# A change to a kernel

A Trainium2 kernel in raw Bass. Each change is traced through the code before it is run; then its result is given, and at the end why.

## The inputs

From the reference program:

~~~python
D_MODEL = 1024
BATCH = 1
SEQ = 2048
DEPTH = 1
DEC_BATCH = 8
DEC_SEQ = 1
PAST_LEN = 16384
PAGE_SIZE = 128
ML_HEADS = 4
ML_DK = D_MODEL // 8
ML_DV = D_MODEL // 8
ML_WIDTH = ML_HEADS * ML_DV
ML_QK_WIDTH = ML_HEADS * ML_DK
ML_CHUNK = 128
CM_HEADS = 4
CM_HEAD_DIM = D_MODEL // 8
CM_WIDTH = CM_HEADS * CM_HEAD_DIM
CM_CHUNK = 128
MIX_WIDTH = ML_WIDTH + CM_WIDTH
IN_SIZES = (ML_QK_WIDTH, ML_QK_WIDTH, ML_WIDTH, ML_WIDTH, ML_HEADS, ML_HEADS, CM_WIDTH, CM_WIDTH)
N_IN = sum(IN_SIZES)
D_FF = -(-8 * D_MODEL // (3 * 256)) * 256
N_MOD = 6
EPS = 1e-6
kernel_name = "hybrid_mlstm_chunkmlp_decode_step"
_drawn_inputs = setup_inputs
def setup_inputs(seed: int = 0) -> dict:
    key = jax.random.key(seed)
    ks = jax.random.split(key, 24)
    f = jnp.float32
    nrm = lambda k_, s: jax.random.normal(k_, s, f)
    inp = {}
    inp['x_prompt'] = nrm(ks[0], (BATCH, SEQ, D_MODEL))
    inp['x_sample'] = nrm(ks[1], (DEC_BATCH, DEC_SEQ, D_MODEL))
    inp['c_prompt'] = nrm(ks[2], (BATCH, D_MODEL))
    inp['c_sample'] = nrm(ks[3], (DEC_BATCH, D_MODEL))
    inp['state_mlstm_C'] = 0.5 * nrm(ks[4], (DEPTH, DEC_BATCH, ML_HEADS, ML_DV, ML_DK))
    inp['state_mlstm_n'] = 0.5 * nrm(ks[5], (DEPTH, DEC_BATCH, ML_HEADS, ML_DK))
    inp['state_mlstm_m'] = nrm(ks[6], (DEPTH, DEC_BATCH, ML_HEADS))
    inp['w_ada'] = nrm(ks[7], (DEPTH, D_MODEL, N_MOD * D_MODEL)) * D_MODEL ** -0.5
    inp['b_ada'] = 0.02 * nrm(ks[8], (DEPTH, N_MOD * D_MODEL))
    inp['g_norm1'] = 1.0 + 0.05 * nrm(ks[9], (DEPTH, D_MODEL))
    inp['w_in'] = nrm(ks[10], (DEPTH, D_MODEL, N_IN)) * D_MODEL ** -0.5
    f_bias = jnp.broadcast_to(jnp.linspace(3.0, 6.0, ML_HEADS, dtype=f), (DEPTH, ML_HEADS))
    i_bias = 0.1 * nrm(ks[11], (DEPTH, ML_HEADS))
    inp['b_gate'] = jnp.concatenate([i_bias, f_bias + 0.05 * nrm(ks[12], (DEPTH, ML_HEADS))], axis=-1)
    inp['g_mlstm_head'] = 1.0 + 0.05 * nrm(ks[13], (DEPTH, ML_HEADS, ML_DV))
    inp['ln_v_g'] = 1.0 + 0.05 * nrm(ks[14], (DEPTH, CM_HEADS, CM_HEAD_DIM))
    inp['ln_v_b'] = 0.02 * nrm(ks[15], (DEPTH, CM_HEADS, CM_HEAD_DIM))
    inp['w_s'] = nrm(ks[16], (DEPTH, CM_HEADS, CM_CHUNK, CM_CHUNK)) * CM_CHUNK ** -0.5
    inp['b_s'] = 1.0 + 0.1 * nrm(ks[17], (DEPTH, CM_HEADS, CM_CHUNK))
    inp['w_out'] = nrm(ks[18], (DEPTH, MIX_WIDTH, D_MODEL)) * MIX_WIDTH ** -0.5
    inp['g_norm2'] = 1.0 + 0.05 * nrm(ks[19], (DEPTH, D_MODEL))
    inp['w_gate_up'] = nrm(ks[20], (DEPTH, D_MODEL, 2 * D_FF)) * D_MODEL ** -0.5
    inp['w_down'] = nrm(ks[21], (DEPTH, D_FF, D_MODEL)) * D_FF ** -0.5
    inp['g_final'] = 1.0 + 0.05 * nrm(ks[22], (D_MODEL,))
    return inp
def setup_inputs(seed=0):
    import zlib
    import numpy as np
    out = dict(_drawn_inputs(seed))
    spreads = {}
    factors = {'g_mlstm_head': 4.37, 'ln_v_b': 2.856}
    for name, (base, spread) in spreads.items():
        noise = np.random.default_rng([zlib.crc32(name.encode()), seed]).standard_normal(out[name].shape)
        drawn = base * np.exp(spread * noise) if base else spread * noise
        out[name] = __import__('jax').numpy.asarray(drawn.astype(out[name].dtype))
    for name, factor in factors.items():
        out[name] = (out[name] * factor).astype(out[name].dtype)
    return out
~~~

## The kernel

This version passes the check below. Parts that the changes do not touch are left out, as marked.

~~~python
from contextlib import ExitStack
import concourse.bass as bass
from concourse import mybir
F32 = mybir.dt.float32
F32R = mybir.dt.float32r
BF16 = mybir.dt.bfloat16
ALU = mybir.AluOpType
ACT = mybir.ActivationFunctionType
AX = mybir.AxisListType
P = 128
D = 1024
KT = D // P
SEQ = 2048
BLK = 512
NBLK = SEQ // BLK
TT = BLK // P
# ... lines 17 to 23 left out
DFF = 2816
FT = DFF // P
# ... lines 26 to 37 left out
S_DOWN = S_UP + 2 * FT
OUT_Q = KT // 2
DOWN_Q = FT // 2
N_DOWN = 2 * DOWN_Q
QM = FT // 2
HB = BLK // 2
PIECES = ((0, 4), (4, 8), (8, QM))
SEVEN_K = ((0, 2), (2, 4), (4, 6), (6, 8), (8, 9), (9, QM))
# ... lines 46 to 55 stand in the diff
       20, "CMS", "CU0", 21, "CU1", "ML", 22, "CU2", 23, "CU3"]
SAMPLES = {2: ("SG", "SV"), 3: ("SW",), 4: ("SD",), 6: ("SC",), 7: ("C0", "C1"), 8: ("C2", "C3"),
# ... lines 58 to 61 left out
N_ADA = NMOD * D // BLK
# ... lines 63 to 65 left out
N_TH_IN = 7
# ... lines 67 to 70 left out
    def __init__(self, sem, per=0, before=0):
        self.sem, self.per, self.before = sem, per, before
    def at(self, blk, n):
        return blk * self.per + (self.before + n)
def hybrid_step(nc, x_prompt, x_sample, c_prompt, c_sample, state_C, state_n, state_m, w_ada, b_ada,
# ... lines 76 to 79 left out
    with ctx:
        base = 16896
        def place(name, shape, dt, at):
            return nc.alloc_sbuf_tensor_at(name, shape, dt, offset=base + at)
# ... lines 84 to 95 left out
        xn = place("xn", [P, KT, TT, P], F32, HL)
# ... lines 97 to 99 left out
        x_sb, X = new("x_sb", [P, TT, D], F32)
        x1, X1 = new("x1", [P, TT, D], F32)
        work, WK = new("work", [P, 4, BLK], F32)
# ... lines 103 to 105 left out
        raw2, _ = new("raw2", [P, KT, P], F32)
        kb = 1024
# ... lines 108 to 122 left out
        quad = place("quad", [P, QM, 4, HB], F32, U)
        part = place("part", [P, QM, 4, HB], F32R, U + 44 * kb)
# ... lines 125 to 135 stand in the diff
        vg = place("vg", [P, H, PN], F32, X1 + 4 * kb)
        k_tm = place("k_tm", [P, H, P], F32, X1 + 6 * kb + 128)
        col = place("col", [P, TT, P], F32, X1 + 8 * kb + 128)
        RT = place("RT", [P, BLK], F32, X1 + 10 * kb + 128)
        R1 = place("R1", [P, BLK], F32, X1 + 12 * kb + 128)
        CN, _ = new("CN", [P, H, PN], F32)
# ... lines 142 to 151 left out
        ident, _ = new("ident", [P, P], F32)
# ... lines 153 to 169 left out
        WD, _ = new("WD", [P, TT, H], F32)
        dd, _ = new("dd", [P, 4, H], F32)
        SS, _ = new("SS", [P, TT, H], F32)
# ... lines 173 to 175 left out
        MV, _ = new("MV", [P, TT, H, 2], F32)
# ... lines 177 to 229 left out
        for n, w in (("g", 8), ("pg", 8), ("bg", 8), ("nA", 4), ("e", 4), ("l", 4), ("lf", 4), ("mi", 4), ("m", 4),
                     ("m0", 4), ("em", 4), ("qk", 4), ("nq", 4), ("den", 4), ("den2", 4), ("quant", 16),
# ... lines 232 to 236 left out
        assert base + top[0] <= 229344, top[0]
        gt1 = place("gt1", [P, D], F32, U)
# ... lines 239 to 245 stand in the diff
        T = bank[2:4]
        SP_, EP_, N1, N2 = bank[4:8]
        def two_banks(first, step):
            return banks[:, first:first + step + 1:step, 0:2 * PN].rearrange("p b (h e) -> p b h e", e=PN)
        PV, QC, KV = two_banks(4, 2), two_banks(5, 2), two_banks(2, 1)
        s_gu = N1[:, 0:FT * 2 * NB].rearrange("p (i u b) -> p i u b", u=2, b=NB)
# ... lines 252 to 254 left out
        NT_BANK = [SP_, EP_, N1, N2]
        FIRST_NORM_BANK = [EP_, G[0], SP_, N1, N2, T[0], G[1], T[1]]
        UP_NORM_BANK = [G[0], SP_, EP_, N1, N2, T[0], T[1], G[1]]
        OUT_BANK = [G[0], T[0], T[1], G[1]]
        DOWN_BANK = [T[0], T[1], G[0], G[1]]
        SEVEN_BANK = {P1: T, P2: T, P5: G, P6: (N1, N2), P7: T, P3: G, P4: T}
        sems = {}
        def sem(name):
            if name not in sems:
                sems[name] = ctx.enter_context(nc.semaphore(name))
            return sems[name]
# ... lines 266 to 285 left out
        def signal(name, per, before=0):
            return Signal(sem(name), per, before)
        raw_in = [signal(f"raw_in{i}", 16 * (S_DOWN // 2 + 1)) for i in range(2)]
        sev_in = [signal(f"sev_in{i}", 16 * (NSEV // 3 - (i < 2))) for i in range(3)]
# ... lines 290 to 296 stand in the diff
        lo_done = signal("lo_done", NSLAB)
        slab_used = signal("slab_used", NSLAB, 1)
        evac = signal("evac", N_WIN + FT, 1)
        silu_done = signal("silu_done", FT, 1)
        gated = signal("gated", FT, 1)
        act_hi_done = signal("act_hi_done", FT)
        act_ready = signal("act_ready", FT)
        tile_ps = signal("tile_ps", 2 * (TT - 1))
# ... lines 305 to 311 stand in the diff
        ms = signal("ms", TT + 2, 1)
# ... lines 313 to 318 left out
        h32 = signal("h32", 2 * KT, KT)
# ... lines 320 to 364 left out
        def sev_product(n):
            prod, w = divmod(n, len(SEVEN_K))
            return prod, SEVEN_K[w], w == 0, w == len(SEVEN_K) - 1
        def sev_end(prod):
            return S_DOWN + len(SEVEN_K) * (prod + 1)
# ... lines 370 to 382 stand in the diff
        ada_v = w_ada[0].rearrange("(k p) n -> p k n", p=P)
# ... lines 384 to 388 left out
        down_v = w_down[0].rearrange("(k p) n -> p k n", p=P)
# ... lines 390 to 409 left out
        def _(sp):
            sp.dma_start(xs[0:NB, :], c_sample).then_inc(sem("c_in"), 16)
            sp.dma_start(xs[NB:R, :], c_prompt).then_inc(sem("cp_in"), 16)
            sp.dma_start(mod0[:, :], b_ada[:, 0:N_ADA0 * BLK].broadcast_to([R, N_ADA0 * BLK]))\
# ... lines 414 to 416 left out
            def load(blk, s, src, nk):
                if blk is not None:
                    sp.wait_ge(lo_done.sem, lo_done.at(blk, s - 1))
                sp.dma_start(raw[:, s % 2, 0:nk, :], src).then_inc(raw_in[s % 2].sem, 16)
# ... lines 421 to 427 stand in the diff
                if n < 2:
                    sp.wait_ge(lo_done.sem, lo_done.at(blk, S_DOWN + n - 1))
                    done = raw_in[n]
                else:
# ... lines 432 to 442 stand in the diff
                sp.dma_start(pairs(raw, s % 2), view[:, 2 * q:2 * q + 2, j * BLK:(j + 1) * BLK])\
                    .then_inc(raw_in[s % 2].sem, 16)
            def gate_row(done, dst, n, c0, c1):
                sp.dma_start(dst, gate_rows[n:n + 1, c0:c1].broadcast_to([P, c1 - c0])).then_inc(done.sem, 16)
            load_in(None, 0)
            load_in(None, 1)
            def sample_loads(s):
                if s == 3:
                    sp.wait_ge(sem("proj_out"), 16 * N_TH_IN)
                    for dst, src in ((proj[:, 0:GATE0], proj_rows[:, 0:GATE0]), (proj[:, GATE0:], proj_rows[:, U0:]),
                                     (sm["pg"][:, :], proj_rows[:, GATE0:U0])):
                        sp.dma_start(dst, src).then_inc(sem("proj_in"), 16)
                    for dst, src, single in ((sm["bg"][:, :], b_gate.broadcast_to([NB, 2 * H]), False),
# ... lines 456 to 459 left out
                        sp.dma_start(dst, src, allow_slow_non_contiguous=single).then_inc(sem("state_in"), 16)
                if s == 6:
                    sp.wait_ge(*once("vo_ps"))
                    for i, src in enumerate((ln_g, ln_b)):
                        sp.dma_start(lnrow[:, i, :], src.rearrange("o h e -> o (h e)").broadcast_to([NB, HW]))                            .then_inc(sem("srow_in"), 16)
# ... lines 465 to 473 left out
            def window_loads(blk, last=False):
                for s in range(2, N_WIN):
# ... lines 476 to 481 left out
                    if s == MAX_ROWS_AT + 1:
                        sp.wait_ge(max_out.sem, max_out.at(blk, 16))
                        for c in range(TT):
                            sp.dma_start(decay[:, c], max_rows[:, c * P:(c + 1) * P].unsqueeze(0)
                                         .broadcast_to([P, H, P])).then_inc(decay_in.sem, 16)
            def sp_block(blk):
                window_loads(blk)
                for n in range(N_OUT):
                    j, q = divmod(n, OUT_Q)
                    load_pair(blk, S_OUT + n, out_v, q, j)
                    if n == 0:
# ... lines 493 to 513 stand in the diff
                    sp.dma_start(raw[:, s, :, :], in_v[:, :, c:c + P]).then_inc(raw_in[s].sem, 16)
            def sp_last(blk):
# ... lines 516 to 524 left out
                for n in range(N_OUT):
                    j, q = divmod(n, OUT_Q)
                    load_pair(S_OUT + n, out_v, q, j)
                    if n == 0:
                        sp.wait_ge(sem("gates_out"), 64)
                        sp.wait_ge(b_done.sem, b_done.at(blk, TT))
                        gate_row(gt1_in, gt1[:, :], 0, 0, D)
                        sp.wait_ge(out_read.sem, out_read.at(blk, 0))
# ... lines 533 to 538 left out
                for n in range(N_DOWN):
                    j, q = divmod(n, DOWN_Q)
                    load_pair(S_DOWN + n, down_v, q, j)
                    if n == DOWN_Q + 4:
                        sp.wait_ge(out_read.sem, out_read.at(blk, 3 * TT))
# ... lines 544 to 548 left out
            for i in range(TT):
                sp.wait_ge(sem("y_row"), i + 1)
                sp.wait_ge(y_left.sem, y_left.at(NBLK - 1, i + 1))
                sp.dma_start(y_last[:, i, :], x1[:, i, :]).then_inc(sem("y_rows_out"), 16)
            sp.wait_ge(sem("y_rows_out"), 16 * TT)
        @block.gpsimd
        def _(pool):
            pool.memset(half[:, :], -0.5).then_inc(sem("z_ident"), 1)
            pool.memset(ident[:, :], 0.0).then_inc(sem("z_ident"), 1)
# ... lines 558 to 567 left out
            def power(done, out, src, width, rows):
                pool.tensor_tensor(out, src, half[0:rows, 0:width], ALU.pow).then_inc(done, 1)
# ... lines 570 to 572 left out
            def root(blk, n):
                pool.wait_ge(ms.sem, ms.at(blk, MEANS[n]))
                power(rs.sem, rrt[:, :], msq[:, :], TT, P)
            def tile_root(blk, i):
                pool.wait_ge(ms.sem, ms.at(blk, i + 1))
                t = i % TT
                power(rs.sem, rrt[:, t:t + 1], msq[:, t:t + 1], 1, P)
            pool.sem_inc(x1_free.sem, 1)
# ... lines 581 to 587 left out
            for m, ts in ((0, (4, 5)), (1, (10, 11))):
                for t in ts:
                    pool.wait_ge(thin_ev.sem, thin_ev.at(0, t + 1))
                    pool.dma_start(gate_rows[m:m + 1, t % 2 * BLK:(t % 2 + 1) * BLK], mod_rows(t)[NB:R, :])\
                        .then_inc(sem("gates_out"), 16)
# ... lines 593 to 610 left out
            def samples_mixing():
# ... lines 612 to 624 left out
                pool.tensor_tensor(by_head(lnrow[:, 0, :]), by_head(q8), each_head(sm["bs0"][:, :]), ALU.add).then_inc(done, 1)
# ... lines 626 to 676 stand in the diff
                    samples_state()
# ... lines 678 to 708 left out
                    state_out()
# ... lines 710 to 724 stand in the diff
                        pool.tensor_tensor(x1[:, i, 0:BLK], x1[:, i, 0:BLK], g_fin[:, 0:BLK], ALU.mult)\
# ... lines 726 to 731 left out
                else:
# ... lines 733 to 737 left out
                    pool.sem_inc(x1_free.sem, 1)
# ... lines 739 to 754 left out
        def _(act):
            def fetch(name, dst, src, single=False):
                act.dma_start(dst, src, allow_slow_non_contiguous=single).then_inc(sem(name), 16)
# ... lines 758 to 768 left out
            def squares(blk, n, x_tiles, c0=0, c1=D, part=0, rows=range(TT)):
                if n >= 0:
                    act.wait_ge(ms.sem, ms.at(blk, MEANS[n - 1]))
                before = {-1: -TT, 0: 0, 1: 2 * TT, 2: 3 * TT}[n] + part * TT
                for i in rows:
                    if n >= 0 or i > 0:
                        act.wait_ge(squared.sem, squared.at(blk, before + i))
                    act.activation((up_junk if n == 0 else junk)[:, c0:c1], x_tiles[:, i, c0:c1], ACT.Square,
                                   accum_out=ssum[:, part, i:i + 1]).then_inc(squared.sem, 1)
# ... lines 778 to 781 left out
            def load_ada(t):
                act.wait_ge(thin_used.sem, max(t - 1, N_ADA0))
                act.dma_start(thin_stage(t), ada_v[:, :, t * BLK:(t + 1) * BLK]).then_inc(thin_in[t % 4].sem, 16)
                if t >= N_ADA0 + 4:
                    act.wait_ge(sem("modT_ps"), t - 6)
                    act.wait_ge(sem("gates_out"), 32)
# ... lines 788 to 842 left out
            def split_hi_seven(blk, n):
                (m0, m1), (src, dst, _) = sev_product(n)[1], sev_slot(n)
# ... lines 845 to 851 stand in the diff
                act.wait_ge(raw_in[s].sem, raw_in[s].at(blk, 16 * (S_DOWN // 2 + 2)))
                act.wait_ge(slab_used.sem, slab_used.at(blk, NSLAB - 2 + s))
                act.activation(w_hi[:, s], raw[:, s], ACT.Copy).then_inc(hi_done.sem, 1)
            def first_product_out(blk):
                act.wait_ge(gated.sem, gated.at(blk, FT))
                for i in range(2):
                    if i == 0:
                        act.wait_ge(prod_ps.sem, prod_ps.at(blk, 1))
                    else:
                        act.wait_ge(slab_used.sem, slab_used.at(blk, sev_end(P1)))
                    act.activation(work[:, 2 + i], SEVEN_BANK[P1][i], ACT.Copy).then_inc(u_set.sem, 1)
# ... lines 863 to 869 stand in the diff
            def scale_right(blk, rows):
                act.wait_ge(rs.sem, rs.at(blk, MEANS[1]))
                for i in rows:
                    act.activation(xn[:, KT // 2:KT, i, :],
                                   x_sb[:, i, BLK:D].rearrange("p (k e) -> p k e", e=P), ACT.Copy,
                                   scale=rrt[:, i:i + 1]).then_inc(right_scaled.sem, 1)
# ... lines 876 to 882 stand in the diff
            def mix_slab(blk, s):
# ... lines 884 to 921 left out
            def act_block(blk, last, first=False):
                for step in PRE + MIX:
                    if isinstance(step, int):
                        if first and step == N_WIN // 2:
                            act.wait_ge(sem("gates_out"), 64)
# ... lines 927 to 1014 left out
                for n in range(0 if last else NSEV):
# ... lines 1016 to 1021 left out
                    prod, w = divmod(n, len(SEVEN_K))
# ... lines 1023 to 1077 left out
        def _(ve):
# ... lines 1079 to 1081 left out
            def link(ins):
                at["n"] += 1
                ins.then_inc(chain.sem, 1)
                if at["blk"] is None:
                    ve.wait_ge(chain.sem, at["n"])
                else:
                    ve.wait_ge(chain.sem, chain.at(at["blk"], at["n"]))
# ... lines 1089 to 1155 left out
            def thin_in_rows(t):
# ... lines 1157 to 1160 left out
                row = thin_rows(t)[:, 0:n]
# ... lines 1162 to 1171 left out
            def middle_columns():
                ve.wait_ge(sem("modT_ps"), 7)
                ps = turned(SP_, 2, 5)
# ... lines 1175 to 1439 left out
            def out_tiles(blk, j):
# ... lines 1441 to 1444 left out
                for i in range(TT):
                    tile_ready(blk, 0, j, i, S_OUT + (j + 1) * OUT_Q)
                    link(ve.tensor_tensor(x1[:, i, cols], OUT_BANK[i][:, :], gt1[:, cols], ALU.mult))
                    ve.sem_inc(out_read.sem, 1)
                    ve.tensor_tensor(x1[:, i, cols], x1[:, i, cols], x_sb[:, i, cols], ALU.add)\
                        .then_inc(zadd.sem, 1)
# ... lines 1451 to 1454 left out
            def down_tiles(blk, j, ending=False):
                cols = slice(j * BLK, (j + 1) * BLK)
                ve.wait_ge(gt2_in.sem, gt2_in.at(blk, 16 * (j + 1)))
                if ending:
                    ve.wait_ge(sem("s_read"), N_OUT + 2 * FT + N_DOWN)
                    ve.tensor_copy(s_ev[:, :], SP_[:, :]).then_inc(sem("s_evict"), 1)
                    left_mean(blk, 3 * TT)
                for i in range(TT):
                    tile_ready(blk, 1, j, i, S_DOWN + (j + 1) * DOWN_Q)
                    ve.wait_ge(zadd.sem, zadd.at(blk, (2 + j) * TT + i))
                    link(ve.tensor_tensor(work[:, 0], DOWN_BANK[i][:, :], work[:, 1], ALU.mult))
                    ve.sem_inc(out_read.sem, 1)
                    ve.tensor_tensor(x1[:, i, cols], x1[:, i, cols], work[:, 0], ALU.add)\
                        .then_inc(zadd.sem, 1)
# ... lines 1469 to 1476 left out
            def split_lo_seven(blk, n):
                (m0, m1), (src, hi, lo) = sev_product(n)[1], sev_slot(n)
                ve.wait_ge(hi_done.sem, hi_done.at(blk, S_DOWN + n + 1))
                src, hi, lo = (sev_flat(t, m1 - m0) for t in (src, hi, lo))
                ve.tensor_tensor(lo, src, hi.bitcast(F32), ALU.subtract).then_inc(lo_done.sem, 1)
            def product_ready(blk, prod, i):
                if i == 0:
# ... lines 1484 to 1504 stand in the diff
                    ve.wait_ge(u_set.sem, u_set.at(blk, i + 1))
                    ve.tensor_tensor(work[:, 2 + i], work[:, 2 + i], SEVEN_BANK[P6][i], ALU.add).then_inc(sev_read.sem, 1)
                for i in range(2):
# ... lines 1508 to 1519 stand in the diff
                    rows_11(blk)
                elif n == sev_end(P6) - S_DOWN:
# ... lines 1522 to 1533 stand in the diff
                    ve.scalar_tensor_tensor(out=x1[:, i, BLK:D], in0=x1[:, i, BLK:D], scalar=rrt[:, i:i + 1],
                                            in1=g_fin[:, BLK:D], op0=ALU.mult, op1=ALU.mult).then_inc(sem("y_row"), 1)
# ... lines 1536 to 1557 left out
            def sample_residual(ps, turned, gate, src, out):
                ve.wait_ge(sem("s_turn"), turned)
                ps = ps[:, 0:KT * NB].rearrange("p (k b) -> p k b", b=NB)
# ... lines 1561 to 1563 left out
            def sample_mean(n):
                ve.wait_ge(sem("s_sum_ps"), n)
                ps = EP_[:, KT * NB:] if n == 1 else N2
# ... lines 1567 to 1588 left out
            def ve_block(blk, last, first=False):
# ... lines 1590 to 1660 left out
                def gate_tile(i, m=None, kappa=0):
                    split_lo(blk, S_UP + 1, j=i * 2)
# ... lines 1663 to 1668 stand in the diff
                        out = quad[:, bass.ds(m, 1), kappa::2, :].rearrange("p o t e -> p (o t) e")
                        ve.tensor_tensor(out, both(work[:, 2]), both(G[1][:, :]), ALU.mult).then_inc(gated.sem, 1)
                        ve.wait_ge(act_hi_done.sem, act_hi_done.at(blk, 1) + i)
# ... lines 1672 to 1677 stand in the diff
                    ve.tensor_tensor(act_lo[:, bass.ds(i, 1), :], work[:, 3:4, :],
                                     act_hi[:, bass.ds(i, 1), :].bitcast(F32), ALU.subtract)\
                        .then_inc(act_ready.sem, 1)
                if first:
                    for i in range(2 * N_TH_IN):
                        gate_tile(i, i // 2, i % 2)
                        if i % 2 == 1 and i > 1:
                            thin_in_rows(TH_IN + i // 2 - 1)
                    thin_in_rows(TH_IN + N_TH_IN - 1)
                if last:
# ... lines 1688 to 1696 stand in the diff
                    ve.tensor_copy(C_end[:, :, :], heads(EP_))
# ... lines 1698 to 1708 left out
                for n in range(NSEV + 1):
                    seven_out(blk, n)
                    if n + 2 < NSEV:
# ... lines 1712 to 1717 stand in the diff
                            .then_inc(ms.sem, 1)
                    if n == LEFT_AT:
                        scale_left(blk)
                    norm_tiles(blk, 1, NORM_AFTER.get(n - 1, ()))
# ... lines 1722 to 1724 left out
            ve_block(0, False, first=True)
            with ve.Fori(1, NBLK - 1) as blk:
# ... lines 1727 to 1729 left out
            ve.tensor_copy(s_y[0:NB, BLK:D], NT_BANK[1][0:NB, :]).then_inc(sem("s_done"), 1)
        @block.tensor
        def _(pe):
# ... lines 1733 to 1748 left out
            pe.sem_inc(thin_ev.sem, 2)
            pe.sem_inc(h_ready.sem, 2)
# ... lines 1751 to 1753 left out
            pe.transpose(T[0][:, 0:NPR], prm[:, :], ident[0:NPR, 0:NPR]).then_inc(sem("small_ps"), 1)
            def spatial_constants(step):
                if step == 0:
                    pe.wait_ge(sem("ws_masked"), 1)
                    pe.wait_ge(h32.sem, h32.at(0, 0))
# ... lines 1759 to 1885 left out
            def tile_product(out, slot, x_hi, x_lo, k0, i, start, stop, before_k=None):
                lo, hi = pairs(w_lo, slot), pairs(w_hi, slot)
# ... lines 1888 to 1895 left out
            def seven_products(blk):
                for n in range(NSEV):
                    prod, (m0, m1), begins, ends = sev_product(n)
                    _, hi, lo = sev_slot(n)
                    pe.wait_ge(lo_done.sem, lo_done.at(blk, S_DOWN + n + 1))
                    for i in range(2):
                        if begins and prod == P2:
                            pe.wait_ge(u_set.sem, u_set.at(blk, i + 1))
                        if begins and prod in (P7, P3, P4):
                            pe.wait_ge(sev_read.sem, sev_read.at(blk, {P7: 0, P3: 4, P4: 6}[prod] + i + 1))
                        for m in range(m0, m1):
                            if i == 0 and prod <= P2:
                                pe.wait_ge(act_ready.sem, act_ready.at(blk, 2 * m + prod + 1))
                            if i == 0 and prod > P2 and m % 4 == 0:
                                pe.wait_ge(part_lo.sem, part_lo.at(blk, 3 * (prod - P5) + m // 4 + 1))
                            x_hi, x_lo = (part[:, m, 2 * (prod % 2) + j, i * P:(i + 1) * P] for j in range(2))
                            w = slice((m - m0) * BLK, (m - m0 + 1) * BLK)
                            high, low = (sev_flat(t, 2)[:, w] for t in (hi, lo))
                            out = SEVEN_BANK[prod][i]
                            start = begins and m == m0 and prod in (P1, P5, P6, P7)
                            stop = ends and m == m1 - 1
# ... lines 1917 to 1919 left out
                        if ends and i == 0:
                            ins.then_inc(prod_ps.sem, 1)
                    ins.then_inc(slab_used.sem, 1)
                    if n in NORM_AFTER:
                        if n == min(NORM_AFTER):
                            pe.wait_ge(sev_read.sem, sev_read.at(blk, 4))
                        norm_out(blk, NORM_AFTER[n])
            def sample_sum(out):
                pe.wait_ge(sem("s_sq"), sums_done[0] + 1)
                mm(out[:, 0:KT * NB], onerow[:, :], s_sq[:, :, :].rearrange("p k b -> p (k b)"), start=True,
# ... lines 1930 to 1934 left out
            def up_norm(blk, last):
                def turn(i, ks):
                    for k in ks:
                        if i == 0 and k in (0, 5, 6, 7):
                            pe.wait_ge(out_read.sem, out_read.at(blk, TT + {0: 1, 5: 2, 6: 3, 7: 4}[k]))
# ... lines 1940 to 1946 left out
                for k in range(KT // 2, KT):
                    if last and UP_NORM_BANK[k] is N2:
                        pe.wait_ge(sem("s_evict"), 1)
                    for i in range(TT):
# ... lines 1951 to 1963 stand in the diff
                for k in range(KT):
                    w = slice(H * k, H * k + P)
                    if k == 0:
                        pe.wait_ge(h32.sem, h32.at(0, FIRST_NORM_BANK.index(G[0]) + 1 - KT))
# ... lines 1968 to 1974 left out
            def gates(blk):
                pe.wait_ge(h32.sem, h32.at(blk, 0))
# ... lines 1977 to 2232 left out
~~~

## The check

Each version is built for the chip and then run in the instruction-level simulator with its race detector on. The run must end, and the outputs must be finite and agree with the reference within bounds. A version can fail by a data race, a semaphore race, a deadlock, NaN or inf, wrong values, a read of memory that it has not written, or a refusal by the build. The simulator fills memory that was never written with NaN and refuses most reads of bytes that still belong to an earlier tile.

## Change 1, to the kernel above

~~~diff
--- before.py
+++ after.py
@@ -46,10 +46,10 @@
 NSEV = 7 * len(SEVEN_K)
 NSLAB = S_DOWN + NSEV
 P1, P2, P5, P6, P7, P3, P4 = range(7)
-NORM_AFTER = {31: (0, 1), 33: (2, 3), 37: (4, 5), 39: (6, 7)}
-SQUARES_AT = (20, 21, 22, 23)
-MEAN_AT, LEFT_AT, RIGHT_AT = 25, 28, (28, 29)
-G1_AT = 18
+NORM_AFTER = {22: (0, 1), 27: (2, 3), 33: (4, 5), 38: (6, 7)}
+SQUARES_AT = (13, 14, 15, 16)
+MEAN_AT, LEFT_AT, RIGHT_AT = 18, 20, (20, 21)
+SUMS_AT = {0: 0, 1: 1, 2: 2, 3: 3, 4: 4, 5: 5, 7: 6, 8: 7, 9: 8, 10: 9, 11: 10, 12: 11}
 MAX_ROWS_AT = 9
 PRE = [0, 1, 2, 3, "R1", 4, "V0", "R2", 5, "V1", "R3", 6, "V2", 7, "R4", "V3", 8, 9, "COL", 10, "WD", 11]
 MIX = ["A0", 12, "B0", 13, "A1", 14, "B1", 15, "A2", "GV", 16, "B2", 17, "VST", 18, "A3", 19, "SO", "B3",
@@ -125,11 +125,10 @@
         s_quad = place("s_quad", [P, QM, HB], F32, X)
         w2_hi, w2_lo = (place("w2_" + n, [P, KT, P], F32R, HT + at * kb) for n, at in (("hi", 8), ("lo", 12)))
         w3_hi, w3_lo = (place("w3_" + n, [P, KT, P], F32R, U + at * kb) for n, at in (("hi", 0), ("lo", 4)))
-        wd_in = place("wd_in", [P, 2, D], F32, X)
-        wd_sums = place("wd_sums", [P, 4, BLK], F32, X + 8 * kb)
+        wd_tmp = place("wd_tmp", [P, 7, BLK], F32, X)
+        gate_full = raw2[:, :, :].rearrange("p k n -> p (k n)")
         both = lambda ap: ap.rearrange("p (a b) -> p a b", b=HB)
         t_sum = [quad[:, 2 + 2 * i:4 + 2 * i, 0, :] for i in range(2)]
-        gate_right = quad[:, 6:8, 0, :]
         next_tmp = [quad[:, 8:10, i, :] for i in range(2)]
         E_sb = place("E_sb", [P, H, P], F32, X1)
         P_sb = place("P_sb", [P, H, P], F32, X1 + 2 * kb)
@@ -239,7 +238,7 @@
         gate_rows = nc.dram_tensor("gate_rows", [2, D], F32).ap()
         max_rows = nc.dram_tensor("max_rows", [H, BLK], F32).ap()
         proj_rows = nc.dram_tensor("proj_rows", [NB, N_IN], F32).ap()
-        wd_scratch = nc.dram_tensor("wd_scratch", [4, P, QM, BLK], F32).ap()
+        wd_scratch = nc.dram_tensor("wd_scratch", [7, P, QM, BLK], F32).ap()
         banks = ctx.enter_context(nc.psum_tensor("banks", [P, 8, 512], F32))
         bank = [banks[:, i, :] for i in range(8)]
         G = bank[0:2]
@@ -290,7 +289,9 @@
         prod_ps = signal("prod_ps", 7)
         u_set = signal("u_set", 2)
         sev_read = signal("sev_read", 12)
-        quad_sum = signal("quad_sum", 12)
+        quad_sum = signal("quad_sum", 4 * QM)
+        wd_scaled = signal("wd_scaled", 0)
+        wd_summed = signal("wd_summed", 0)
         part_hi = signal("part_hi", 15)
         part_lo = signal("part_lo", 15)
         hi_done = signal("hi_done", NSLAB)
@@ -305,7 +306,7 @@
         out_read = signal("out_read", 2 * TT, 1)
         zadd = signal("zadd", 4 * TT)
         gt1_in = signal("gt1_in", 16)
-        gt2_in = signal("gt2_in", 32)
+        gt2_in = signal("gt2_in", 0)
         x_in = signal("x_in", 16)
         x_next = signal("x_next", 1)
         squared = signal("squared", 4 * TT, TT)
@@ -370,13 +371,13 @@
         def sev_slot(n):
             if n % 3 < 2:
                 return raw[:, n % 3], w_hi[:, n % 3], w_lo[:, n % 3]
-            return (raw2, w2_hi, w2_lo) if n < 36 else (raw2, w3_hi, w3_lo)
+            return (raw2, w2_hi, w2_lo) if n < 33 else (raw2, w3_hi, w3_lo)
         def sev_flat(t, nk):
             return t.rearrange("p k n -> p (k n)")[:, 0:nk * BLK]
         def sev_landed(n):
             return sev_in[n % 3], 16 * (n // 3 + (n % 3 == 2))
         def piece_source(prod, m0, m1):
-            return {P5: s_quad[:, m0:m1, :], P6: s_quad[:, m0:m1, :], P7: quad[:, m0:m1, 2, :],
+            return {P5: s_quad[:, m0:m1, :], P6: quad[:, m0:m1, 0, :], P7: quad[:, m0:m1, 2, :],
                     P3: quad[:, m0:m1, 1, :], P4: quad[:, m0:m1, 3, :]}[prod]
         def each_head(ap, n=P):
             return ap.unsqueeze(2).broadcast_to([ap.shape[0], ap.shape[1], n])
@@ -421,7 +422,6 @@
             def load_in(blk, s):
                 c = IN_COLS[s]
                 load(blk, s, in_v[:, :, c:c + P], KT)
-            even_odd = w_down[0].rearrange("(m t p) n -> p t m n", t=2, p=P)
             def load_seven(blk, n):
                 prod, (m0, m1), _, _ = sev_product(n)
                 dst = sev_slot(n)[0]
@@ -432,11 +432,7 @@
                     if n > 2:
                         sp.wait_ge(lo_done.sem, lo_done.at(blk, S_DOWN + n - 2))
                     done = sev_in[n % 3]
-                if prod in (P1, P2, P3):
-                    kappa, c = {P1: (0, 0), P2: (1, 0), P3: (1, BLK)}[prod]
-                    src = even_odd[:, kappa, m0:m1, c:c + BLK]
-                else:
-                    src = wd_scratch[{P5: 0, P6: 1, P7: 2, P4: 3}[prod], :, m0:m1, :]
+                src = wd_scratch[(0, 2, 1, 5, 4, 3, 6)[prod], :, m0:m1, :]
                 sp.dma_start(sev_flat(dst, m1 - m0).rearrange("p (k n) -> p k n", n=BLK), src).then_inc(done.sem, 16)
             def load_pair(blk, s, view, q, j):
                 sp.wait_ge(lo_done.sem, lo_done.at(blk, s - 1))
@@ -493,21 +489,15 @@
                         sp.wait_ge(sem("gates_out"), 64)
                         sp.wait_ge(b_done.sem, b_done.at(blk, TT))
                         gate_row(gt1_in, gt1[:, :], 0, 0, D)
-                        sp.wait_ge(out_read.sem, out_read.at(blk, 0))
-                        gate_row(gt2_in, work[:, 1], 1, 0, BLK)
                 with sp.Fori(0, FT) as i:
                     for u in range(2):
                         sp.wait_ge(lo_done.sem, lo_done.at(blk, S_UP + u - 1) + i * 2)
                         sp.dma_start(raw[:, u, :, :], up_v[:, :, bass.ds(i * P + u * DFF, P)])\
                             .then_inc(raw_in[u].sem, 16)
                 for n in range(NSEV):
-                    if n == len(SEVEN_K) * P5:
-                        sp.wait_ge(sem("wd_out"), 16 * QM)
+                    if n < len(SEVEN_K):
+                        sp.wait_ge(sem("wd_out"), 16 * SEVEN_K[n][1])
                     load_seven(blk, n)
-                    if n == G1_AT:
-                        sp.wait_ge(quad_sum.sem, quad_sum.at(blk, 9))
-                        sp.dma_start(gate_right, gate_rows[1:2, BLK:D].rearrange("o (a b) -> o a b", b=HB)
-                                     .broadcast_to([P, 2, HB])).then_inc(gt2_in.sem, 16)
                 for s in range(2):
                     sp.wait_ge(lo_done.sem, lo_done.at(blk, NSLAB - 2 + s))
                     c = IN_COLS[s]
@@ -626,51 +616,17 @@
                 pool.wait_ge(done, 5)
                 pool.tensor_tensor(q8, lnrow[:, 0, :], u8, ALU.mult).then_inc(done, 1)
             def down_sums():
+                pool.wait_ge(sem("gates_out"), 64)
+                pool.dma_start(gate_full, gate_rows[1:2, :].broadcast_to([P, D])).then_inc(sem("wd_gate"), 16)
                 pool.wait_ge(zadd.sem, zadd.at(0, 2 * TT))
                 pairs_v = w_down[0].rearrange("(m t p) n -> m p t n", t=2, p=P)
-                done = sem("wd_sum")
                 for m in range(QM):
-                    if m > 0:
-                        pool.wait_ge(done, 4 * m)
-                    pool.dma_start(wd_in[:, :, :], pairs_v[m]).then_inc(sem("wd_in"), 16)
-                    pool.wait_ge(sem("wd_in"), 16 * (m + 1))
-                    if m > 0:
-                        pool.wait_ge(sem("wd_out"), 16 * m)
-                    b11, b12, b21, b22 = (wd_in[:, i, j * BLK:(j + 1) * BLK] for i in range(2) for j in range(2))
-                    pool.tensor_tensor(wd_sums[:, 0], b12, b11, ALU.subtract).then_inc(done, 1)
-                    pool.tensor_tensor(wd_sums[:, 2], b22, b12, ALU.subtract).then_inc(done, 1)
-                    pool.wait_ge(done, 4 * m + 1)
-                    pool.tensor_tensor(wd_sums[:, 1], b22, wd_sums[:, 0], ALU.subtract).then_inc(done, 1)
-                    pool.wait_ge(done, 4 * m + 3)
-                    pool.tensor_tensor(wd_sums[:, 3], b21, wd_sums[:, 1], ALU.subtract).then_inc(done, 1)
-                    pool.wait_ge(done, 4 * m + 4)
-                    pool.dma_start(wd_scratch[:, :, m, :].rearrange("q p n -> p q n"), wd_sums[:, :, :])\
+                    pool.dma_start(wd_tmp[:, 0:4, :].rearrange("p (t j) n -> p t (j n)", t=2), pairs_v[m])\
+                        .then_inc(sem("wd_in"), 16)
+                    pool.wait_ge(wd_summed.sem, m + 1)
+                    pool.dma_start(wd_scratch[:, :, m, :].rearrange("q p n -> p q n"), wd_tmp[:, :, :])\
                         .then_inc(sem("wd_out"), 16)
-                pool.wait_ge(sem("wd_out"), 16 * QM)
-            def quad_sums(blk):
-                def total(first, out, a, b, op):
-                    for i, (m0, m1) in enumerate(PIECES):
-                        pool.tensor_tensor(out(m0, m1), a(m0, m1), b(m0, m1), op).then_inc(quad_sum.sem, 1)
-                    pool.wait_ge(quad_sum.sem, quad_sum.at(blk, first + 3))
-                s = lambda m0, m1: s_quad[:, m0:m1, :]
-                a11, a12, a21, a22 = (lambda m0, m1, q=q: quad[:, m0:m1, q, :] for q in range(4))
-                def low_parts(prod):
-                    for i, (m0, m1) in enumerate(PIECES):
-                        n = 3 * (prod - P5) + i + 1
-                        pool.wait_ge(part_hi.sem, part_hi.at(blk, n))
-                        hi, lo = (part[:, m0:m1, 2 * (prod % 2) + j, :] for j in range(2))
-                        pool.tensor_tensor(lo, piece_source(prod, m0, m1), hi.bitcast(F32), ALU.subtract)\
-                            .then_inc(part_lo.sem, 1)
-                    pool.wait_ge(part_lo.sem, part_lo.at(blk, 3 * (prod - P5) + 3))
-                pool.wait_ge(gated.sem, gated.at(blk, FT))
-                pool.wait_ge(act_ready.sem, act_ready.at(blk, FT))
-                total(0, s, a21, a22, ALU.add)
-                total(3, a21, a11, a21, ALU.subtract)
-                low_parts(P5)
-                total(6, s, s, a11, ALU.subtract)
-                low_parts(P6)
-                total(9, a12, a12, s, ALU.subtract)
-                return low_parts
+                    pool.wait_ge(sem("wd_out"), 16 * (m + 1))
             def pool_block(blk, last, first=False):
                 if last:
                     samples_mixing()
@@ -710,15 +666,13 @@
                 if not last:
                     if first:
                         down_sums()
-                    low_parts = quad_sums(blk)
+                    pool.wait_ge(part_lo.sem, part_lo.at(blk, 3))
+                    pool.wait_ge(quad_sum.sem, quad_sum.at(blk, 9 if first else 4 * QM))
                     pool.dma_start(x_sb[:, :, :], x_v[bass.ds(blk + 1, 1)].rearrange("o p i d -> p (o i) d"))\
                         .then_inc(x_in.sem, 16)
                     pool.wait_ge(x_in.sem, x_in.at(blk, 32))
                     pool.sem_inc(x_next.sem, 1)
-                    low_parts(P7)
-                    low_parts(P3)
                     root(blk, 1)
-                    low_parts(P4)
                 if last:
                     pool.wait_ge(squared.sem, squared.at(blk, 3 * TT))
                     for i in range(TT):
@@ -845,7 +799,7 @@
                 done, count = sev_landed(n)
                 act.wait_ge(done.sem, done.at(blk, count))
                 act.wait_ge(slab_used.sem, slab_used.at(blk, S_DOWN + max(n - 2, 0)))
-                if n == 38:
+                if n == 35:
                     act.wait_ge(part_lo.sem, part_lo.at(blk, 13))
                 act.activation(sev_flat(dst, m1 - m0), sev_flat(src, m1 - m0), ACT.Copy).then_inc(hi_done.sem, 1)
             def split_hi_next(blk, s):
@@ -863,7 +817,8 @@
             def high_part(blk, prod, i):
                 m0, m1 = PIECES[i]
                 if prod != P4:
-                    act.wait_ge(quad_sum.sem, quad_sum.at(blk, {P5: 0, P7: 3, P6: 6, P3: 9}[prod] + i + 1))
+                    first = {P5: 0, P7: 3, P6: 6, P3: 9}[prod] + i + 1
+                    act.wait_ge(quad_sum.sem, quad_sum.at(blk, first if isinstance(blk, int) else 4 * QM))
                 act.wait_ge(slab_used.sem, slab_used.at(blk, sev_end(prod - 2)))
                 act.activation(part[:, m0:m1, 2 * (prod % 2), :], piece_source(prod, m0, m1), ACT.Copy)\
                     .then_inc(part_hi.sem, 1)
@@ -876,7 +831,7 @@
             def norm_tile(blk, n, k, a_col, b_col):
                 act.wait_ge(trx.sem, trx.at(blk, n * KT + k + 1))
                 act.wait_ge(h_ready.sem, h_ready.at(blk, n * KT + k - 1))
-                ps = UP_NORM_BANK[k] if n == 0 else NT_BANK[k % 4] if n == 1 else FIRST_NORM_BANK[k]
+                ps = UP_NORM_BANK[k] if n == 0 else NT_BANK[k % 2] if n == 1 else FIRST_NORM_BANK[k]
                 out = next_tmp[k % 2] if n == 1 else work[:, 2 + k % 2]
                 act.activation(out, both(ps[:, :]) if n == 1 else ps[:, :], ACT.Identity,
                                scale=a_col[:, k:k + 1], bias=b_col[:, k:k + 1]).then_inc(h32.sem, 1)
@@ -1484,21 +1439,13 @@
                     ve.wait_ge(prod_ps.sem, prod_ps.at(blk, prod + 1))
                 else:
                     ve.wait_ge(slab_used.sem, slab_used.at(blk, sev_end(prod)))
-            def gained(blk, i, row, j, gate, src):
-                link(ve.tensor_tensor(both(work[:, 0]), src, gate, ALU.mult))
-                out = x1[:, row, j * BLK:(j + 1) * BLK]
-                ve.tensor_tensor(out, out, work[:, 0], ALU.add).then_inc(zadd.sem, 1)
-                ve.wait_ge(zadd.sem, zadd.at(blk, i))
-            gate_left = both(work[:, 1])
             def rows_11(blk):
-                ve.wait_ge(gt2_in.sem, gt2_in.at(blk, 16))
                 for i in range(2):
                     product_ready(blk, P2, i)
-                    link(ve.tensor_tensor(both(work[:, 0]), both(SEVEN_BANK[P2][i]), gate_left, ALU.mult))
+                    out = x1[:, i, 0:BLK]
+                    ve.tensor_tensor(out, out, SEVEN_BANK[P2][i], ALU.add).then_inc(zadd.sem, 1)
+                    ve.wait_ge(zadd.sem, zadd.at(blk, 2 * TT + i + 1))
                     ve.sem_inc(sev_read.sem, 1)
-                    out = x1[:, i, 0:BLK]
-                    ve.tensor_tensor(out, out, work[:, 0], ALU.add).then_inc(zadd.sem, 1)
-                    ve.wait_ge(zadd.sem, zadd.at(blk, 2 * TT + i + 1))
             def sums_u(blk):
                 for i in range(2):
                     product_ready(blk, P6, i)
@@ -1508,12 +1455,48 @@
                     ve.wait_ge(sev_read.sem, sev_read.at(blk, 3 + i))
                     ve.tensor_tensor(t_sum[i], both(work[:, 2 + i]), both(SEVEN_BANK[P5][i]), ALU.add)\
                         .then_inc(sev_read.sem, 1)
-            def rows_with(blk, prod, j, gate, parts, row0, count):
+            def rows_with(blk, prod, j, parts, row0, count):
                 for i in range(2):
                     product_ready(blk, prod, i)
                     link(ve.tensor_tensor(both(work[:, 0]), parts[i], both(SEVEN_BANK[prod][i]), ALU.add))
                     ve.sem_inc(sev_read.sem, 1)
-                    gained(blk, 2 * TT + count + i + 1, row0 + i, j, gate, both(work[:, 0]))
+                    out = x1[:, row0 + i, j * BLK:(j + 1) * BLK]
+                    ve.tensor_tensor(out, out, work[:, 0], ALU.add).then_inc(zadd.sem, 1)
+                    ve.wait_ge(zadd.sem, zadd.at(blk, 2 * TT + count + i + 1))
+            def low_part(blk, prod, i):
+                m0, m1 = PIECES[i]
+                hi, lo = (part[:, m0:m1, 2 * (prod % 2) + j, :] for j in range(2))
+                ve.wait_ge(part_hi.sem, part_hi.at(blk, 3 * (prod - P5) + i + 1))
+                ve.tensor_tensor(lo, piece_source(prod, m0, m1), hi.bitcast(F32), ALU.subtract)\
+                    .then_inc(part_lo.sem, 1)
+            def quad_total(which, ms):
+                a11, a12, a21, a22 = (quad[:, ms, q, :] for q in range(4))
+                s1 = s_quad[:, ms, :]
+                out, a, b, op = ((s1, a21, a22, ALU.add), (a21, a11, a21, ALU.subtract), (a11, s1, a11, ALU.subtract),
+                                 (a12, a12, a11, ALU.subtract))[which]
+                ve.tensor_tensor(out, a, b, op).then_inc(quad_sum.sem, 1)
+            def quad_piece(n):
+                which, i = divmod(n, 3)
+                if which >= 2:
+                    ve.wait_ge(quad_sum.sem, {2: 0, 3: 6}[which] + i + 1)
+                quad_total(which, slice(*PIECES[i]))
+            def quad_tile(blk, m):
+                for which in range(4):
+                    if which >= 2:
+                        ve.wait_ge(quad_sum.sem, quad_sum.at(blk, {2: 1, 3: 3}[which]) + m * 4)
+                    quad_total(which, bass.ds(m, 1))
+            def down_scale(m, t):
+                if t == 0:
+                    ve.wait_ge(sem("wd_gate"), 16)
+                    ve.wait_ge(sem("wd_in"), 16 * (m + 1))
+                row = wd_tmp[:, 2 * t:2 * t + 2, :].rearrange("p j n -> p (j n)")
+                ve.tensor_tensor(row, row, gate_full, ALU.mult).then_inc(wd_scaled.sem, 1)
+            def down_sum(m, j):
+                ve.wait_ge(wd_scaled.sem, 5 * m + (2, 2, 4, 5)[j])
+                b = [wd_tmp[:, i] for i in range(7)]
+                out, in0, in1 = ((b[4], b[3], b[1]), (b[1], b[1], b[0]), (b[5], b[3], b[1]), (b[6], b[2], b[5]))[j]
+                done = wd_summed if j == 3 else wd_scaled
+                ve.tensor_tensor(out, in0, in1, ALU.subtract).then_inc(done.sem, 1)
             def seven_out(blk, n):
                 u_sum = [both(work[:, 2 + i]) for i in range(2)]
                 if n == sev_end(P2) - S_DOWN:
@@ -1522,12 +1505,11 @@
                     sums_u(blk)
                 elif n == sev_end(P7) - S_DOWN:
                     ve.wait_ge(sev_read.sem, sev_read.at(blk, 6))
-                    ve.wait_ge(gt2_in.sem, gt2_in.at(blk, 32))
-                    rows_with(blk, P7, 1, gate_right, t_sum, 2, 2)
+                    rows_with(blk, P7, 1, t_sum, 2, 2)
                 elif n == sev_end(P3) - S_DOWN:
-                    rows_with(blk, P3, 1, gate_right, u_sum, 0, 4)
+                    rows_with(blk, P3, 1, u_sum, 0, 4)
                 elif n == NSEV:
-                    rows_with(blk, P4, 0, gate_left, u_sum, 2, 6)
+                    rows_with(blk, P4, 0, u_sum, 2, 6)
             def final_rows(blk):
                 def right_half(i):
                     ve.wait_ge(rs.sem, rs.at(blk, TT + i + 1))
@@ -1663,6 +1645,9 @@
                     ve.wait_ge(evac.sem, evac.at(blk, N_WIN + 1) + i)
                     ve.tensor_tensor(work[:, 2], work[:, 2], G[0][:, :], ALU.mult).then_inc(silu_done.sem, 1)
                     split_lo(blk, S_UP + 2, j=i * 2)
+                    if first and kappa == 1:
+                        for j in range(4):
+                            down_sum(m, j)
                     ve.wait_ge(slab_used.sem, slab_used.at(blk, S_UP + 2) + i * 2)
                     ve.wait_ge(silu_done.sem, silu_done.at(blk, 1) + i)
                     if not last:
@@ -1672,6 +1657,11 @@
                         ve.tensor_tensor(part[:, bass.ds(m, 1), 2 * kappa + 1, :], quad[:, bass.ds(m, 1), kappa, :],
                                          part[:, bass.ds(m, 1), 2 * kappa, :].bitcast(F32), ALU.subtract)\
                             .then_inc(act_ready.sem, 1)
+                        if first and kappa == 0:
+                            for t in range(2):
+                                down_scale(m, t)
+                        if not first and kappa == 1:
+                            quad_tile(blk, m)
                         return
                     ve.tensor_tensor(work[:, 3], work[:, 2], G[1][:, :], ALU.mult).then_inc(gated.sem, 1)
                     ve.wait_ge(act_hi_done.sem, act_hi_done.at(blk, 1) + i)
@@ -1688,9 +1678,12 @@
                     with ve.Fori(0, FT) as i:
                         gate_tile(i)
                 else:
-                    with ve.Fori(N_TH_IN if first else 0, QM) as m:
-                        for kappa in range(2):
-                            gate_tile(m * 2 + kappa, m, kappa)
+                    for i in range(2 * N_TH_IN, FT if first else 0):
+                        gate_tile(i, i // 2, i % 2)
+                    if not first:
+                        with ve.Fori(0, QM) as m:
+                            for kappa in range(2):
+                                gate_tile(m * 2 + kappa, m, kappa)
                 ve.wait_ge(slab_used.sem, slab_used.at(blk, S_DOWN))
                 if last:
                     ve.wait_ge(sem("fin_ps"), 1)
@@ -1712,6 +1705,13 @@
                         split_lo_seven(blk, n + 2)
                     elif n != NSEV - 1:
                         split_lo(blk, NSLAB + (n == NSEV))
+                    if first and n in SUMS_AT:
+                        quad_piece(SUMS_AT[n])
+                        if SUMS_AT[n] == 11:
+                            ve.sem_inc(quad_sum.sem, 4 * QM - 12)
+                    prod, w = divmod(n, len(SEVEN_K))
+                    if P2 <= prod < P4 and w < len(PIECES):
+                        low_part(blk, prod + 1, w)
                     if n == MEAN_AT:
                         ve.wait_ge(squared.sem, squared.at(blk, 3 * TT))
                         ve.tensor_scalar(msq[:, :], ssum[:, 0, :], 1.0 / D, EPS, ALU.mult, ALU.add)\
@@ -1951,13 +1951,13 @@
                         turn(i, (k,))
             def norm_out(blk, ks):
                 for k in ks:
-                    if k >= 4:
-                        pe.wait_ge(h32.sem, h32.at(blk, KT + k - 3))
+                    if k >= 2:
+                        pe.wait_ge(h32.sem, h32.at(blk, KT + k - 1))
                     for i in range(TT):
                         if k % 4 == 0:
                             half_scaled = left_scaled if k == 0 else right_scaled
                             pe.wait_ge(half_scaled.sem, half_scaled.at(blk, i + 1))
-                        ins = pe.transpose(NT_BANK[k % 4][:, i * P:(i + 1) * P], xn[:, k, i, :], ident[:, :])
+                        ins = pe.transpose(NT_BANK[k % 2][:, i * P:(i + 1) * P], xn[:, k, i, :], ident[:, :])
                     ins.then_inc(trx.sem, 1)
             def first_products():
                 slab_ready(0, 0)
~~~

### Trace

1. The diff in order.
 - Constants: norms move to n = 22, 27, 33, 38; squares, mean and scaling move earlier; `SUMS_AT` is new.
 - Placements: `wd_in`/`wd_sums` become `wd_tmp` [P,7,BLK] at X; `gate_full` is a view of `raw2`; `gate_right` goes.
 - `wd_scratch` has 7 planes.
 - Signals: `quad_sum` is 44 per block; `wd_scaled` and `wd_summed` are new; `gt2_in` has per 0.
 - `sev_slot` threshold is 33, and the P6 source is `quad[...,0,:]`.
 - SP: all seven products load from scratch, waiting on `wd_out` for n < 6.
 - Pool: `down_sums` only moves data; `quad_sums` and the low parts leave Pool.
 - ACT: part_lo wait at n == 35, new `quad_sum` thresholds, `NT_BANK[k % 2]`.
 - VE: takes the scaling, the differences, the quad sums and the low parts.
 - PE: norm banks alternate over two.

2. Scratch planes. `wd_tmp[0:4]` receives W11, W12, W21, W22 (t outer, j inner). `down_sum` writes b4 = W22-W12, b1 = W12-W11, b5 = W22-b1, b6 = W21-b5. The map (0,2,1,5,4,3,6) gives P1 W11, P2 W21, P5 b1, P6 b5, P7 b4, P3 W22 and P4 b6. The old map gave P5 W12-W11, P6 W22 minus that, P7 W22-W12, P4 W21 minus the second. They agree. The gate scales output columns before the differences, so dropping the later multiply is algebraically right.

3. Counts of `wd_scaled`: two scalings and three differences make 5 per m. For m = 0 the waits are 2, 2, 4, 5; for m = 10 they are 52, 52, 54, 55. The read of the new b1 waits for 4 (two scalings, j=0, j=1), which covers it. The fourth difference raises `wd_summed` to m+1, and Pool's store waits for it. Closed.

4. Pool's transfers. The load for m+1 follows `pool.wait_ge(sem("wd_out"), 16 * (m + 1))`, so only one store is in flight and the fill cannot overwrite a plane being stored. The first load waits for `zadd.at(0, 2 * TT)`, after the residual reads of `x_sb`. VE scales m only after `wd_in` 16(m+1). Closed.

5. `gate_full` in `raw2`: can SP's load of slab 2 overwrite it while m = 10 is still to be scaled? Slab 2 waits for `wd_out` 96, only m = 0..5. But SP has already passed slab 1's `lo_done.at(blk, S_DOWN)`. That last increment is the first split of tile 21, which VE issues after both scalings of m = 10 in tile 20. VectorE is a strict FIFO by the Trainium skill (TensorE page, queue depths). Tile 21 runs its other waited VE work after that increment. No fault is taken here. Earlier users of `raw2` in the first block, if any, would stand in omitted lines.

6. Scratch reads. Slab n needs m below `SEVEN_K[n][1]`: waits are 32, 64, 96, 128, 144, 176 for n = 0..5. Each m is stored by one DMA adding 16, and Pool waits for each, so partial counts do not mix. Closed.

7. Who shares X? `wd_tmp` takes 7*2048 = 14336 bytes from X. `s_quad` takes 11*256*4 = 11264 bytes from X. So `s_quad[:, 0:4, :]` is bytes 0..4095, the same as `wd_tmp[:, 0:2]`. Formerly Pool wrote `s_quad` itself, after `pool.wait_ge(sem("wd_out"), 16 * QM)`. Now VE writes it. Does VE know that the store of m = 10 has finished reading?

8. Follow block 0. In tile 21 VE runs `down_sum(10, 3)`, raising `wd_summed` to 11. Pool then issues the m = 10 store of all of `wd_tmp`, which ends with `wd_out` 176. VE finishes the tile, waits `slab_used.at(blk, S_DOWN)` (a PE count), and enters the seven loop. At n = 0, `split_lo_seven(blk, 2)` waits for `hi_done` of slab 2. ACT gives that after slab 2 landed, and SP issued that load after `wd_out` 96. Then `quad_piece(0)` runs: `which` is 0, so its own wait is skipped, and `quad_total` writes `s_quad[:, 0:4]`.

9. Is there another path to 176? Slab 3 implies 128, slab 4 144, slab 5 176. VE reaches slab 5's split at n = 3, but pieces 0, 1, 2 of `s_quad` are written at n = 0, 1, 2. Even piece 2 (bytes 8192..11263) has only 144 behind it. Pool's own wait for 176 is followed by waits on VE, with no signal back before `x_next`. PE and ACT wait on no `wd_out` in the printed lines. The few VE lines before the loop that are left out are unchanged, and the old VE did not write `s_quad`. So the DMA's reads and VE's writes of the same bytes are unordered. The store moves 1.8 MB, several microseconds, so a real overlap is also plausible.

10. Quad sums in later blocks. Per m the four totals wait for 4m+1 before S2 and 4m+3 before S4; in block 0 the pieces wait for 1..3 and 7..9. The top-up of 32 restores 44. Here `x_sb` no longer holds needed residual rows once gate tiles run. Closed.

11. Moved norms: `next_tmp[1]` is `quad[:, 8:10, 1, :]`, which is rows 8 and 9 of S3, the P3 source. `high_part` of P3 waits `slab_used.at(sev_end(P6))`, meaning n = 23 is done, and VE makes P3's piece 2 low part at n = 26. Norm tiles 0 and 1 now follow n = 22, and VE calls `norm_tiles` for them at n = 23. Formerly Pool's `low_parts(P3)` preceded `root(blk, 1)`, which gated the scaling and so the norm; that order is gone. Tile 1's write can land before S3 is consumed, giving wrong P3 products. The exact ACT and `norm_tiles` lines are left out, but VE's placement points to corruption.

12. Remaining places. `t_sum` overwrites `quad[:, 2:6, 0]` from n = 18; S2's last low part is at n = 14. Closed. Two norm banks: PE waits for `h32` of k-2 before reusing a bank, which matches. The `gt2_in` per 0 fits loads now made only in the last block.

13. Weighing. The X overlap is met first, in block 0 as the seven products begin, and no printed wait orders it on any schedule. The `next_tmp` overlap comes later and would show as wrong values if the race went unreported. The forecast is a data race between the last `wd_tmp` store and the first `s_quad` writes.

Verdict before the run: it fails with a data race (chance of passing: 7 in 100).

### Result

The version failed with a data race.

~~~text
RaceCondition: Single-core race (core 0)
WRITE(s_quad_78) without proper synchronization with prior op READ(wd_tmp_83) that updates wd_out to 176, but this WRITE only waited on wd_out >= 160. The prior op is SDMA packets on SWDGE queue 0 (qPoolDynamic) engines 0,1,2,3,4,5,6,7,8,9,10,11,12,13,14,15 (#27 on engine 0).
Prior Instruction I-1029 :  PL DMACopy wait:S[wd_summed]>=11 out=[dt.float32@wd_scratch_set+5120:[[5632, 128], [720896, 7], [1, 512]]] in=[dt.float32@wd_tmp_83_set:[[3584, 128], [512, 7], [1, 512]]] queue=qPoolDynamic mode=Copy oob_is_err=True cce_op=AluOpType.bypass single_packet=False ant_dge_precooked=False  update:S[wd_out]+=16
Current Instruction I-4663 : DVE TensorTensor out=[dt.float32@s_quad_78_set:[[2816, 128], [1, 1024]]] in=[dt.float32@quad_76_set+512:[[11264, 128], [1024, 4], [1, 256]], dt.float32@quad_76_set+768:[[11264, 128], [1024, 4], [1, 256]]] op=AluOpType.add  update:S[quad_sum]++1
~~~

## Trying a fix

Steps 7 to 9 found this fault: I-1029 is Pool's `wd_tmp` store that takes `wd_out` to 176, and I-4663 is `quad_piece(0)` writing `s_quad` with only 160 known. The mended line gives VectorE that count. Step 11's `next_tmp[1]` overlap gets free rows. Two same-order slips follow: PE's count-4 wait after slab 22 precedes slab 23, which P6's eviction needs, and the 32 top-up is unwaited.

~~~diff
--- before.py
+++ after.py
@@ -130,5 +130,5 @@
         both = lambda ap: ap.rearrange("p (a b) -> p a b", b=HB)
         t_sum = [quad[:, 2 + 2 * i:4 + 2 * i, 0, :] for i in range(2)]
-        next_tmp = [quad[:, 8:10, i, :] for i in range(2)]
+        next_tmp = [quad[:, 8 - 2 * i:10 - 2 * i, 0, :] for i in range(2)]
         E_sb = place("E_sb", [P, H, P], F32, X1)
         P_sb = place("P_sb", [P, H, P], F32, X1 + 2 * kb)
@@ -1478,4 +1478,6 @@
             def quad_piece(n):
                 which, i = divmod(n, 3)
+                if which == 0:
+                    ve.wait_ge(sem("wd_out"), 16 * QM)
                 if which >= 2:
                     ve.wait_ge(quad_sum.sem, {2: 0, 3: 6}[which] + i + 1)
@@ -1709,4 +1711,5 @@
                         quad_piece(SUMS_AT[n])
                         if SUMS_AT[n] == 11:
+                            ve.wait_ge(quad_sum.sem, 12)
                             ve.sem_inc(quad_sum.sem, 4 * QM - 12)
                     prod, w = divmod(n, len(SEVEN_K))
@@ -1922,6 +1925,4 @@
                     ins.then_inc(slab_used.sem, 1)
                     if n in NORM_AFTER:
-                        if n == min(NORM_AFTER):
-                            pe.wait_ge(sev_read.sem, sev_read.at(blk, 4))
                         norm_out(blk, NORM_AFTER[n])
             def sample_sum(out):
~~~

The store's 176 now precedes every `s_quad` write, and Pool needs nothing from VectorE after `wd_summed` 11, so that wait ends. Norm transposes use only `SP_` and `EP_`, so P6's eviction need not precede them. Plane 0 rows 6 to 9 are free after P6's low parts. The remaining risk is the left-out ACT order of norm tiles and high parts, and whatever else shares HT, HL or U at the earlier times. Chance of passing: 69 in 100.

The patched version passed the check.

The run confirms that the patched version has no reported race or deadlock; it was not run on a chip. The patch cures the fault. "Pool needs nothing from VectorE after `wd_summed` 11" holds for that store alone: Pool later waits for `part_lo` 3 and `quad_sum` 9. No run tested the `next_tmp`, top-up or Tensor engine hunk alone.

## Why change 1 failed

An engine's write over bytes that a DMA reads must be ordered after that DMA is complete, here after its full completion count; the Trainium skill's DMA page says only the full increment means a transfer is finished. Pool's own wait gave this before. An engine must also not wait, ahead of its own later work, for a count that needs that work. A chip is exposed too: a late store would write activation sums instead of weights or their differences into `wd_scratch`. Whether they overlap in time was not run.

The trace in hindsight. Steps 7 to 9 decided it. The result settles their doubt about another path to 176.
Step 9, "has only 144 behind it": false. 144 is the slab path only; through the m = 10 load all three `s_quad` pieces have 160 behind them.
Step 10 counted the top-up of 32 but not its order: the failing version raises it without waiting for the twelfth sum. No run reported this; the patched version adds the wait.
Step 11, "rows 8 and 9 of S3": false. Plane 1 is the fourth total, a12 minus a11; the second total is plane 2.
Step 11's overlap was not reported. It rested on left-out ACT and `norm_tiles` lines. The patched version avoids it with rows 6 to 9 of plane 0, whose last low parts are at n = 13 and 14, before the norm at 23.
Step 11, "Tile 1's write can land before S3 is consumed": false for the failing version, because the trace missed a deadlock that comes first. After n = 22 the Tensor engine waits for `sev_read.at(blk, 4)`. The fourth `sev_read` comes from `sums_u`, which waits for the P6 product, and P6 ends only at n = 23 on the same engine. In the printed lines nothing else raises `sev_read` to 4, so the norm is never reached. The race was reported before this. The patched version removes that wait. Step 13's "would show as wrong values" is false for the same reason.
Step 12, "from n = 18": false. `sums_u` writes `t_sum` at n = `sev_end(P6) - S_DOWN` = 24. The place is still closed, since 24 is also after 14.
Step 5 left any earlier `raw2` users unseen and left its "other waited VE work" unnamed.

To carry over. When work that reuses a staging buffer's bytes moves to another engine, check that the new engine's first write is ordered after the last DMA's full completion count, by its own wait or through another semaphore. An earlier count is not enough.
